# A change to a kernel

A Trainium2 kernel in Tile. Each change is traced through the code before it is run; then its result is given, and at the end why.

## The inputs

From the reference program:

~~~python
D_MODEL = 1024
BATCH = 1
SEQ = 1024
DEPTH = 1
N_MEM = 256
D_MIX = D_MODEL
RET_WIDTH = D_MIX // 2
RET_HEADS = 4
RET_HEAD_DIM = RET_WIDTH // RET_HEADS
POOL_WIDTH = D_MIX - RET_WIDTH
POOL_WINDOWS = (2, 4, 8, 16)
POOL_GROUP = POOL_WIDTH // len(POOL_WINDOWS)
IN_COLS = 4 * RET_WIDTH + POOL_WIDTH
CHUNK = 128
ROPE_BASE = 10000.0
XA_HEADS = 4
XA_HEAD_DIM = D_MODEL // XA_HEADS
D_FF = ((8 * D_MODEL // 3 + 255) // 256) * 256
CONV_WIDTH = 3
EPS = 1e-6
DEPTH_2 = 2
N_A_LAYERS = DEPTH_2 // 2
N_B_LAYERS = DEPTH_2 - N_A_LAYERS
HEAD_DIM = 128
GDN_HEADS = D_MODEL // HEAD_DIM
GDN_DK = HEAD_DIM
GDN_DV = HEAD_DIM
GDN_WIDTH = GDN_HEADS * HEAD_DIM
CONV_K = 4
CHUNK_2 = 64
FOX_HEADS = D_MODEL // HEAD_DIM
FOX_WIDTH = FOX_HEADS * HEAD_DIM
Q_BLOCK = 128
_drawn_inputs = setup_inputs
def setup_inputs(seed=0):
    out = dict(first_inputs(seed))
    for name, value in second_inputs(seed + 1).items():
        if name != "x":
            out[name + "_2"] = value
    return out
def setup_inputs(seed=0):
    import zlib
    import numpy as np
    out = dict(_drawn_inputs(seed))
    spreads = {}
    factors = {'ret_gn_g': 5.262,
     'xa_norm_g': 8.0,
     'mem_norm_g': 8.0,
     'ffn_norm_g': 3.037,
     'ffn_conv_b': 6.038,
     'kv_k_norm_2': 3.038,
     'fox_q_norm_2': 4.098}
    for name, (base, spread) in spreads.items():
        noise = np.random.default_rng([zlib.crc32(name.encode()), seed]).standard_normal(out[name].shape)
        drawn = base * np.exp(spread * noise) if base else spread * noise
        out[name] = __import__('jax').numpy.asarray(drawn.astype(out[name].dtype))
    for name, factor in factors.items():
        out[name] = (out[name] * factor).astype(out[name].dtype)
    return out
~~~

## The kernel

This version passes the check below. Parts that the changes do not touch are left out, as marked.

~~~python
import heapq
from contextlib import ExitStack, nullcontext
import numpy as np
import concourse.bass as bass
import concourse.tile as tile
from concourse import mybir
from concourse._compat import with_exitstack
F32 = mybir.dt.float32
F32R = mybir.dt.float32r
I32 = mybir.dt.int32
AF = mybir.ActivationFunctionType
ALU = mybir.AluOpType
# ... lines 13 to 16 left out
S = 1024
D = 1024
NKT = 8
# ... lines 20 to 26 left out
def _consts():
# ... lines 28 to 35 left out
    for h in range(4):
        lg = np.log1p(-(2.0 ** (-5.0 - h)))
        diff = p[None, :] - p[:, None]
        r[:, R_DMAT + h * 128:R_DMAT + (h + 1) * 128] = np.where(diff >= 0, np.exp(lg * np.maximum(diff, 0)), 0.0) * kscale
# ... lines 40 to 49 left out
for _n, _k in (("mix_norm_g", 8), ("ret_gn_g", 4), ("pool_scale", 4), ("xa_norm_g", 8), ("mem_norm_g", 8),
               ("ffn_norm_g", 8), ("final_norm_g", 8), ("gdn_pre_norm_2", 8), ("gdn_o_norm_2", 1),
               ("gdn_post_norm_2", 8), ("kv_norm_2", 8), ("kv_k_norm_2", 1), ("fox_pre_norm_2", 8),
               ("fox_q_norm_2", 1), ("ffn_conv_b", 44)):
    P1[_n] = (_o, _k)
    _o += _k
P1_COLS = _o
POOL_ORDER = (3, 2, 1, 0)
VZ = [("v", 0), ("z", 0), ("v", 1), ("v", 2), ("v", 3), ("z", 1), ("z", 2), ("z", 3)]
# ... lines 59 to 65 stand in the diff
        b.append((name, 0, 8, c0, 128, gain))
    for ft in range(8):
        full("xa_wkv", ft * 128)
    for cg in range(4):
        for half in range(2):
            b.append(("xa_wkv", half * 512, 4, 1024 + cg * 256, 256, None))
    for h in range(4):
        for part in (2, 3, 0, 1):
            full("w_in", part * 512 + h * 128)
# ... lines 75 to 77 left out
        for ft in range(8):
            full(name, ft * 128)
    for ft in range(4, 8):
# ... lines 81 to 84 left out
    for i, n in DOWN:
        for ft in range(8):
            b.append(("ffn_w_down", i * 128, n, ft * 128, 128, None))
# ... lines 88 to 92 left out
    for r0 in (0, 512):
        for cb in range(4):
            b.append(("gdn_w_out_2", r0, 4, cb * 256, 256, None))
    for ft in range(8):
# ... lines 97 to 103 left out
    for cg in range(4):
        for half in range(2):
            b.append(("fox_w_out_2", half * 512, 4, cg * 256, 256, None))
# ... lines 107 to 132 left out
T = dict(xw=6, nr0=2, nrm=2, gq0=10, gat0=1, gat1=3, gk1=1, gk2=7, gq=6, gq2=1, gk0=1, b0s=12, b1s=13, b0=12, b1=10,
# ... lines 134 to 138 left out
def tile_block(ctx, tc, t, out, dbg=None, stop=99):
    nc = tc.nc
    dbg = dbg or {}
    def dump(name, src, sub=None):
        if name in dbg:
            dst = dbg[name] if sub is None else sub(dbg[name])
            nc.sync.dma_start(out=dst, in_=src)
    mm = nc.tensor.matmul
    const = ctx.enter_context(tc.tile_pool(name="const", bufs=1))
    wp = ctx.enter_context(tc.tile_pool(name="wp", bufs=1))
    ab = ctx.enter_context(tc.tile_pool(name="ab", bufs=1))
    tiny = ctx.enter_context(tc.tile_pool(name="tiny", bufs=1))
    dram = ctx.enter_context(tc.tile_pool(name="dram", bufs=1, space=DRAM))
    ps_ctx = ctx.enter_context(ExitStack())
    psg = ps_ctx.enter_context(tc.tile_pool(name="psg", bufs=4, space=PSUM))
    psm = ps_ctx.enter_context(tc.tile_pool(name="psm", bufs=4, space=PSUM))
    def pg(shape=(128, 512)):
        return psg.tile(list(shape), F32, tag="g", name="g")
# ... lines 157 to 160 left out
    strict = cst[:, C_STRICT:C_TRI]
    tri = cst[:, C_TRI:C_NEG]
    par = const.tile([128, 3, 128], F32, name="par")
    warm = const.tile([128, 1], F32, name="warm")
    nc.vector.memset(warm, 0.0)
    nc.scalar.activation(out=warm, in_=warm, func=AF.Square)
    nc.sync.dma_start(out=par, in_=t["params"])
    def prm(name, k=0, n=1):
        o = P1[name][0] + k
# ... lines 170 to 177 stand in the diff
    wq = _blocks()
    wnext = [0, 0]
    wready, wdma = {}, {}
    held_back = {"ffn_w_up"}
    LOOK = 2
    def wload(i):
        _, _, nk, _, ncols, gain = wq[i]
        pool, bufs = (p0, 4) if i < 16 else (wp, 2)
        raw = pool.tile([128, nk, ncols], F32, tag="wraw", name="wraw", bufs=bufs)
        with tc.issue_after(wdma[i - 1].ins) if 0 < i < 20 else nullcontext():
            wdma[i] = nc.sync.dma_start(out=raw, in_=t["w_blocks"][i][:, :nk * ncols].rearrange("p (k c) -> p k c", k=nk))
        hi, lo = [wp.tile([128, nk, ncols], F32R, tag=nm, name=nm, bufs=3) for nm in ("whi", "wlo")]
        wsplit(hi, lo, raw, nk, gain)
        wready[i] = hi, lo
# ... lines 192 to 199 stand in the diff
        pair = wp.tile([128, 8, 2, n], F32R, tag="wpair", name="wpair")
        wsplit(pair[:, :, 0], pair[:, :, 1], raw, 8, gain)
        return pair
    def wtake(held=0):
        i = wnext[0]
        wnext[0] += 1
        wahead(i + LOOK + 1 - held)
        return wready.pop(i)
    def wahead(n):
        while wnext[1] < min(n, len(wq)) and wq[wnext[1]][0] not in held_back:
            wload(wnext[1])
            wnext[1] += 1
    def gemm_ft(consume, nk=NKT, act=None, order=None):
        whi, wlo = wtake()
        hi, lo = act or (ahi, alo)
        ps = [pg(), pg()]
        order = order or range(nk)
        for kt in order:
            for hf in range(2):
                c = slice(hf * 512, (hf + 1) * 512)
                mm(ps[hf], whi[:, kt, :], hi[kt][:, c], start=(kt == order[0]), stop=False)
                mm(ps[hf], whi[:, kt, :], lo[kt][:, c], start=False, stop=False)
            for hf in range(2):
                c = slice(hf * 512, (hf + 1) * 512)
# ... lines 224 to 231 stand in the diff
            if kt == 5 and mid is not None:
                mid()
            mm(ps, whi[:, kt], ahi[kt][:, c], start=(kt == 0), stop=False)
# ... lines 235 to 243 stand in the diff
                                                 op0=ALU.mult, op1=ALU.subtract)
    def rsqrt(y, ss, scale, eps):
        p, n = y.shape
        x = tiny.tile([p, n], F32, tag="rs_x", name="rs_x", bufs=4)
        a = tiny.tile([p, n], F32, tag="rs_a", name="rs_a", bufs=4)
        v = nc.vector
        v.tensor_scalar(x, ss, scale, eps, op0=ALU.mult, op1=ALU.add)
        v.tensor_scalar(y.bitcast(I32), x.bitcast(I32), -0.5, float(0x5F3759DF), op0=ALU.mult, op1=ALU.add)
        for _ in range(3):
# ... lines 253 to 260 left out
    up_d = dram.tile([AHEAD, 128, 2, 512], F32, name="up_d")
# ... lines 262 to 276 left out
        ps = pm((n, 128))
# ... lines 278 to 281 left out
    def token_sums(acc, n=8):
        ss = tiny.tile([128, 8], F32, tag="tsum", name="tsum", bufs=3)
        for a in range(0, n, 4):
            w = min(4, n - a)
            ps = pm((128, w, 128))
            for j in range(w):
                nc.tensor.transpose(ps[:, j], acc[:, (a + j) * 128:(a + j + 1) * 128], ident)
            nc.vector.tensor_reduce(out=ss[:, a:a + w], in_=ps, axis=AX.X, op=ALU.add)
        return ss[:, :n]
    def rope_tables(pool):
# ... lines 292 to 315 left out
        nc.scalar.activation(out=sinx, in_=ang, func=AF.Sin, scale=rc[:, R_SIGN:R_SIGN + 1])
        nc.scalar.activation(out=cos, in_=red, func=AF.Sin, scale=-1.0, bias=halfpi)
    rtc = ctx.enter_context(ExitStack())
# ... lines 319 to 324 left out
    with tc.tile_pool(name="p0", bufs=1, reuse_waits="tile") as p0:
# ... lines 326 to 332 left out
        def squares(acc, src, first, n):
            if first:
                nc.scalar.activation(out=acc, in_=src, func=AF.Square)
                return
            sq = p0.tile([128, n], F32, tag=f"sq{n}", name="sq", bufs=2)
            nc.scalar.activation(out=sq, in_=src, func=AF.Square)
            nc.gpsimd.tensor_tensor(acc, acc, sq, op=ALU.add)
        def load_mem(k):
            nc.sync.dma_start(out=memt[:, k:k + 2], in_=t["mem_t"][k * 128:(k + 2) * 128].rearrange("(k p) m -> p k m", p=128))
            for kt in (k, k + 1):
                last = split(mhi[:, kt], mlo[:, kt], memt[:, kt], scale=prm("mem_norm_g", kt))
            return last
        def load_x(kt):
            x = p0.tile([128, S], F32, tag="x", name="x", bufs=3)
            nc.sync.dma_start(out=x, in_=t["x_t"][kt * 128:(kt + 1) * 128])
            split(ahi[kt], alo[kt], x, scale=prm("mix_norm_g", kt))
            squares(xacc, x, kt == 0, S)
        def norm_of(acc, r, rb, n, row):
            rsqrt(r, token_sums(acc, n), 1.0 / D, EPS)
            to_rows(r, row, p0)
            nc.sync.dma_start(out=rb, in_=row.to_broadcast([128, n * 128]))
        kst = p0.tile([128, 8, 256], F32, name="kst")
        vst = p0.tile([128, 2, 1024], F32, name="vst")
        def wk_ft(ft):
            whi, wlo = wtake()
            ps = pg((128, 256))
# ... lines 359 to 363 left out
        def wv_cg(cg):
            ps = [pg((128, 256)), pg((128, 256))]
            for half in range(2):
                whi, wlo = wtake()
# ... lines 368 to 374 left out
            for b in range(2):
                nc.scalar.activation(out=vst[:, b, cg * 256:(cg + 1) * 256], in_=ps[b], func=AF.Copy, scale=rm[:, b:b + 1])
# ... lines 377 to 380 left out
        for ft in range(8):
# ... lines 382 to 392 left out
        for kt in range(8):
# ... lines 394 to 398 left out
        dump("kst", kst)
        dump("vst", vst)
        dump("h0", ahi[3].bitcast(F32))
    with tc.tile_pool(name="p1", bufs=1, reuse_waits="tile") as p1:
# ... lines 403 to 405 left out
        def rope(dst):
            def consume(hf, ps):
# ... lines 408 to 414 left out
            return consume
        def normed(dst, off):
            def consume(hf, ps):
                v.tensor_tensor(dst[:, off + hf * 512:off + (hf + 1) * 512], ps, rxb[:, hf * 512:(hf + 1) * 512], op=ALU.mult)
            return consume
        def ret_gemm(h):
            vT = p1.tile([128, S], F32, tag="vT", name="vT")
            gs = p1.tile([128, PAD + S], F32, tag="gs", name="gs", bufs=2)[:, PAD:]
            gemm_ft(lambda hf, ps: nc.scalar.copy(vT[:, hf * 512:(hf + 1) * 512], ps))
# ... lines 424 to 436 left out
        def retention(h, tiles):
# ... lines 438 to 445 left out
            for src, dst, sc in ((kT, kN, rc[:, R_ZETA + h:R_ZETA + h + 1]), (vT, vN, None)):
                for a in range(2):
                    ps = pm((128, 4, 128))
                    for j in range(4):
                        n = a * 4 + j
                        nc.tensor.transpose(ps[:, j], src[:, n * 128:(n + 1) * 128], ident)
                    if sc is None:
                        v.tensor_tensor(dst[:, a * 4:a * 4 + 4], ps,
                                        rx[:, a * 4:a * 4 + 4].unsqueeze(2).to_broadcast([128, 4, 128]), op=ALU.mult)
                    else:
                        nc.scalar.activation(out=dst[:, a * 4:a * 4 + 4], in_=ps, func=AF.Copy, scale=sc)
            st = p1.tile([128, 8, 128], F32, tag="vT", name="st")
            sT = p1.tile([128, 8, 128], F32, tag="sT", name="sT")
            for a in range(2):
# ... lines 460 to 469 left out
                for j in range(4):
                    n = a * 4 + j
                    if n == 0:
                        v.tensor_copy(st[:, 1], pk[:, 0])
# ... lines 474 to 478 left out
            for a in range(2):
# ... lines 480 to 487 left out
                sq = p1.tile([128, 512], F32, tag="m1", name="sq", bufs=2)
# ... lines 489 to 493 left out
            for a in range(2):
# ... lines 495 to 500 left out
                v.scalar_tensor_tensor(out=yraw[h][:, c], in0=ps.rearrange("p a b -> p (a b)"),
                                       scalar=prm("ret_gn_g", h), in1=gs[:, c], op0=ALU.mult, op1=ALU.mult)
        def pool_gemm(g):
# ... lines 504 to 508 left out
            while step < w:
# ... lines 510 to 516 left out
            v.scalar_tensor_tensor(out=pl[:, 16:], in0=cur[:, PAD + 16:], scalar=1.0 / w, in1=u[:, PAD + 16:],
                                   op0=ALU.mult, op1=ALU.subtract)
            v.tensor_tensor(pl[:, :16], cur[:, PAD:PAD + 16], cnt, op=ALU.mult)
            v.tensor_tensor(pl[:, :16], pl[:, :16], u[:, PAD:PAD + 16], op=ALU.subtract)
            split(plhi, pllo, pl)
            return plhi, pllo
        def pool_out(g, pl):
            for hf in range(2):
# ... lines 525 to 529 left out
                nc.scalar.activation(out=yraw[4 + g][:, c], in_=ps, func=AF.Copy, scale=prm("pool_scale", g))
# ... lines 531 to 534 left out
        raw = p1.tile([128, 4, 128], F32, tag="m1", name="pwraw", bufs=2)
        nc.sync.dma_start(out=raw, in_=t["pool_w"][0].rearrange("g c d -> c g d"))
        split(pwhi, pwlo, raw)
        for g in POOL_ORDER:
            pool_out(g, pool_gemm(g))
        for kt in (0, 1, 2, 3, 7, 6, 5, 4):
            for hf in range(2):
                c = slice(hf * 512, (hf + 1) * 512)
                split(ahi[kt][:, c], alo[kt][:, c], yraw[kt][:, c])
            dump("ycat", yraw[kt], lambda d: d[kt])
    rtc.close()
    res_ctx = ctx.enter_context(ExitStack())
    res = res_ctx.enter_context(tc.tile_pool(name="res", bufs=1, reuse_waits="tile"))
    def new_acc(tag="acc", pool=None):
        return (pool or res).tile([128, S], F32, tag=tag, name=tag)
    def add_square(acc, first, src, c, sq=None):
        if sq is None:
            sq = acc[:, c] if first else res.tile([128, 512], F32, tag="sq", name="sq", bufs=2)
        nc.scalar.activation(out=sq, in_=src, func=AF.Square)
        if not first:
            nc.gpsimd.tensor_tensor(acc[:, c], acc[:, c], sq, op=ALU.add)
    def row_bcast(dst, col):
        for a in range(2):
# ... lines 558 to 561 left out
            nc.scalar.copy(dst[:, a * 512:(a + 1) * 512], ps.rearrange("p a b -> p (a b)"))
    def norm_stat(acc, hf):
        ss = tiny.tile([128, 4], F32, tag="hss", name="hss", bufs=2)
        r = tiny.tile([128, 4], F32, tag="hr", name="hr", bufs=2)
        ps = pm((128, 4, 128))
        for j in range(4):
            nc.tensor.transpose(ps[:, j], acc[:, hf * 512 + j * 128:hf * 512 + (j + 1) * 128], ident)
        nc.vector.tensor_reduce(out=ss, in_=ps, axis=AX.X, op=ALU.add)
        rsqrt(r, ss, 1.0 / D, EPS)
        yield
        ps = pm((128, 4, 128))
        for j in range(4):
            mm(ps[:, j], r[:, j:j + 1].to_broadcast([128, 128]), ident, start=True, stop=True)
        yield ps.rearrange("p a b -> p (a b)")
    def residual_add(ft, hf, ps, acc, sq=None):
        c = slice(hf * 512, (hf + 1) * 512)
        nc.vector.tensor_tensor(xT[ft][:, c], ps, xT[ft][:, c], op=ALU.add)
        if acc is not None:
            add_square(acc, ft == 0, xT[ft][:, c], c, sq)
    def split_x(gain):
        for kt in range(8):
            for hf in range(2):
                c = slice(hf * 512, (hf + 1) * 512)
                last = split(ahi[kt][:, c], alo[kt][:, c], xT[kt][:, c], scale=gain[:, kt:kt + 1])
        return last
    acc = new_acc()
    xT = [res.tile([128, S], F32, tag=f"xT{i}", name=f"xT{i}") for i in range(8)]
    for ft in range(8):
        nc.sync.dma_start(out=xT[ft], in_=t["x_t"][ft * 128:(ft + 1) * 128])
        gemm_ft(lambda hf, ps: residual_add(ft, hf, ps, acc), order=(0, 1, 2, 3, 7, 6, 5, 4))
        dump("x1", xT[ft], lambda d: d[ft])
    if stop <= 1:
        return
    with tc.tile_pool(name="p3", bufs=1, reuse_waits="tile") as p3:
        for ft in range(4):
            nc.sync.dma_start(out=x1_d[ft], in_=xT[ft])
        split_x(prm("xa_norm_g", 0, 8))
        ss = token_sums(acc)
# ... lines 600 to 603 left out
        def xa_query(ft):
            q[ft] = [p3.tile([128, S], F32R, tag=nm, name=nm, bufs=3) for nm in ("qhi", "qlo")]
            def consume(hf, ps):
                c = slice(hf * 512, (hf + 1) * 512)
                split(q[ft][0][:, c], q[ft][1][:, c], ps)
            gemm_ft(consume)
        def xa_load(h):
            kv[h] = []
            raw = p3.tile([128, 2, 2, 256], F32, tag="phi", name="kvraw", bufs=2)
            for i, (nm, src) in enumerate((("k", kt_d[:, 2 * h:2 * h + 2]), ("v", v_d[:, :, h * 256:(h + 1) * 256]))):
                hi, lo = [p3.tile([128, 2, 256], F32R, tag=nm + o, name=nm + o, bufs=2) for o in ("hi", "lo")]
                nc.sync.dma_start(out=raw[:, i], in_=src)
                split(hi, lo, raw[:, i])
                kv[h] += [hi, lo]
        def xa_scores(h, hf):
            p = p3.tile([128, 4, 256], F32, tag="p", name="p", bufs=2)
            mx = tiny.tile([128, 4], F32, tag="mx", name="mx", bufs=2)
            sm = tiny.tile([128, 4], F32, tag="sm", name="sm", bufs=2)
            n0 = hf * 4
            khi, klo = kv[h][:2]
            for a in range(2):
# ... lines 625 to 634 left out
                nc.vector.tensor_reduce(out=mx[:, c2], in_=ps, axis=AX.X, op=ALU.max)
                nc.vector.scalar_tensor_tensor(out=mx[:, c2], in0=mx[:, c2], scalar=-1.0,
                                               in1=r16[:, n0 + a * 2:n0 + a * 2 + 2], op0=ALU.mult, op1=ALU.mult)
                for j in range(2):
                    i = a * 2 + j
                    nc.scalar.activation(out=p[:, i], in_=ps[:, j], func=AF.Exp, scale=r16[:, n0 + i:n0 + i + 1],
# ... lines 641 to 645 left out
        def xa_values(h, hf, p):
            phi, plo = [p3.tile([128, 2, 512], F32R, tag=nm, name=nm, bufs=2) for nm in ("phi", "plo")]
            for mb in range(2):
# ... lines 649 to 651 left out
                split(phi[:, mb], plo[:, mb], ps.rearrange("p a b -> p (a b)"))
            c = slice(hf * 512, (hf + 1) * 512)
            vhi, vlo = kv[h][2:]
            for fb in range(2):
                kt = 2 * h + fb
                ps = pg()
# ... lines 658 to 662 left out
                if kt < 4:
                    nc.scalar.copy(xT[kt][:, c], ps)
                else:
                    split(ahi[kt][:, c], alo[kt][:, c], ps)
# ... lines 667 to 669 left out
        ps = {}
        for h in range(4):
# ... lines 672 to 680 left out
            elif h == 2:
# ... lines 682 to 685 left out
                for kt in range(4):
                    for hf in range(2):
                        c = slice(hf * 512, (hf + 1) * 512)
                        split(ahi[kt][:, c], alo[kt][:, c], xT[kt][:, c])
                    nc.sync.dma_start(out=xT[kt], in_=x1_d[kt])
# ... lines 691 to 694 left out
        acc = new_acc()
        def xo_put(ft, hf, ps):
            residual_add(ft, hf, ps, acc)
            c = slice(hf * 512, (hf + 1) * 512)
            nc.sync.dma_start(out=x2_d[ft, :, c], in_=xT[ft][:, c])
        mano = ctx.enter_context(ExitStack())
        mano.enter_context(tc.manual_schedule(engines={mybir.EngineType.PE}))
        for ft in range(4):
            gemm_ft(lambda hf, ps: xo_put(ft, hf, ps))
        for ft in range(4, 7):
            half_ft(wtake(), 0, lambda hf, ps: xo_put(ft, hf, ps))
    gfp = const.tile([128, 8], F32, name="gfp")
    gf2 = const.tile([128, 8], F32, name="gf2")
    nc.vector.tensor_tensor(gf2, prm("final_norm_g", 0, 8), prm("final_norm_g", 0, 8), op=ALU.mult)
    nc.vector.tensor_tensor(gfp, prm("final_norm_g", 0, 8), prm("gdn_pre_norm_2", 0, 8), op=ALU.mult)
    v = nc.vector
    stc = ExitStack()
    stp = stc.enter_context(tc.tile_pool(name="stp", bufs=1, side="right", reuse_waits="tile"))
    op = {}
    for nm in ("B11", "B21", "T2"):
        op[nm] = [stp.tile([128, 4, 512], F32R, name=nm + x) for x in "hl"]
    for i, nm in enumerate(("T1", "T3", "B22", "T4")):
        op[nm] = [x[:, 2 * i:2 * i + 2].rearrange("p a (b c) -> p (a b) c", b=2) for x in (ahi_t, alo_t)]
    raws, units, ups = {}, {}, {}
    first_up = next(i for i, x in enumerate(wq) if x[0] == "ffn_w_up")
    h0, h1 = slice(0, 512), slice(512, 1024)
    def two():
        return stp.tile([128, 2, 512], F32, tag="two", name="two")
    def up_raw(n, pool, tag):
# ... lines 724 to 731 stand in the diff
        g.tensor_tensor(rv[:, 0], rg[:, 0], rv[:, 0], op=ALU.subtract)
        g.tensor_tensor(sm[:, 0], rv[:, 1], rv[:, 0], op=ALU.subtract)
        raws[j] = rg, rv, sm
    UNITS = [(0, j) for j in range(AHEAD)] + [(1, 0), (1, 1), (2, 0), (3, 0), (3, 1)]
    for j in range(2, AHEAD):
        UNITS += [(1, j)] + ([(3, j - 1)] if j > 2 else []) + [(2, j)]
    for j in range(AHEAD, NFF):
        UNITS += [(0, j), (1, j), (3, j - 1), (2, j)]
    UNITS.append((3, NFF - 1))
    made = [0]
    def up_make(n=1):
        for u, j in UNITS[made[0]:made[0] + n]:
            made[0] += 1
            hi, lo = units[u, j] = [wp.tile([128, 2, 4, 128], F32R, tag=nm, name=nm, bufs=3) for nm in ("whi", "wlo")]
            if u == 0 and j < AHEAD:
# ... lines 747 to 753 stand in the diff
            elif u == 2:
                split(hi[:, 0], lo[:, 0], rv[:, 0])
                if j == 0:
                    split(hi[:, 1], lo[:, 1], raws[1][1][:, 0])
            else:
                split(hi[:, 0], lo[:, 0], rg[:, 0])
                split(hi[:, 1], lo[:, 1], rv[:, 1])
                del raws[j]
            if u == 1:
                (nc.vector if j < 2 else nc.gpsimd).tensor_tensor(rg[:, 0], rg[:, 1], sm[:, 0], op=ALU.subtract)
    PROD = {1: ("B11", 0, 0), 2: ("B21", 0, 1), 3: ("B22", 3, 0), 4: ("T4", 3, 1), 5: ("T1", 1, 1), 6: ("T2", 1, 0),
            7: ("T3", 2, 0)}
# ... lines 766 to 771 stand in the diff
        more = {} if start else {"skip_group_check": True}
        for k in range(4):
            if k == 1 and mid is not None:
                mid()
            mm(ps, whi[:, k], hi[:, k], start=(start and k == 0), stop=False, **more)
            mm(ps, whi[:, k], lo[:, k], start=False, stop=False, **more)
# ... lines 778 to 872 stand in the diff
        v.scalar_tensor_tensor(out=c, in0=a[:, 1:1 + S], scalar=par[:, 1, 44 + j:45 + j], in1=c, op0=ALU.mult, op1=ALU.add)
        v.scalar_tensor_tensor(out=c, in0=a[:, 0:S], scalar=par[:, 1, j:j + 1], in1=c, op0=ALU.mult, op1=ALU.add)
        return c
    def new_a():
        a = p4.tile([128, 2 + S], F32, tag="a", name="a", bufs=4)
        nc.gpsimd.memset(a[:, :2], 0.0)
        return a
    def keep(nm, bufs, ps, more=None):
        x = p4.tile([128, 512], F32, tag=nm, name=nm, bufs=bufs)
        if more is None:
            nc.scalar.copy(x, ps)
        else:
            v.tensor_tensor(x, ps, more, op=ALU.add)
        return x
    def gates(j):
        u = ups[j]
        u["g"] = g = conv(j, u["ag"])
        nc.scalar.activation(out=g, in_=g, func=AF.Silu)
    def values(j):
        u = ups.pop(j)
        c = conv(NFF + j, u["av"])
        v.tensor_tensor(u["g"], u["g"], c, op=ALU.mult)
        nc.sync.dma_start(out=hid_d[j], in_=u["g"])
    def p12(j):
        u = ups[j] = {"X": pg(), "ag": new_a()}
        product(u["X"], 1, j, True)
        P1 = keep("P1", 1, u["X"])
        y = pg()
        product(y, 2, j, True)
        v.tensor_tensor(u["ag"][:, 2:514], y, P1, op=ALU.add)
    def p6(j, U2=None):
        if j >= AHEAD:
            u = ups[j]
            product(u["X"], 6, j, False)
            u["U2"] = keep("U2", 2, u["X"])
            return
        u = ups[j] = {}
        if U2 is None:
            U2 = p4.tile([128, 512], F32, tag="U2", name="U2", bufs=2)
            nc.sync.dma_start(out=U2, in_=up_d[j, :, 0])
        ps = pg()
        product(ps, 6, j, True)
        u["U2"] = U2
        v.tensor_tensor(U2, ps, U2, op=ALU.add)
    def p5(j):
        u = ups[j]
        if j < AHEAD:
            u["X"] = pg()
        product(u["X"], 5, j, j < AHEAD)
        u["W"] = keep("W", 2, u["X"], u["U2"] if j < AHEAD else None)
    def p7(j):
        u = ups[j]
        u["Y"] = pm()
        product(u["Y"], 7, j, True)
    def c22(j):
        u = ups[j]
        u["av"] = new_a()
        v.tensor_tensor(u["av"][:, 514:], u["Y"], u["W"], op=ALU.add)
    def p3(j):
        u = ups[j]
        product(u["X"], 3, j, False)
        if j < AHEAD:
            u["ag"] = new_a()
            nc.sync.dma_start(out=u["ag"][:, 2:514], in_=up_d[j, :, 1])
            v.tensor_tensor(u["ag"][:, 514:], u["X"], u["U2"], op=ALU.add)
        else:
            nc.scalar.copy(u["ag"][:, 514:], u["X"])
        gates(j)
    def p4_(j):
        u = ups[j]
# ... lines 943 to 948 stand in the diff
    for j in range(2):
        p6(j, both[:, j])
# ... lines 951 to 976 stand in the diff
            up_make()
        if j < NFF:
            p6(j)
            up_make()
        if j > 2:
            p3(j - 1)
        if j < NFF:
            p5(j)
        if j > 2:
            p4_(j - 1)
            up_make()
        if j < NFF:
            p7(j)
            c22(j)
            up_make()
    assert made[0] == len(UNITS)
    p4c.close()
    stc.close()
    for i in range(first_up, first_up + 2 * NFF):
        wdma[i] = wdma[first_up - 1]
    wnext[:] = [first_up + 2 * NFF] * 2
    res_ctx = ctx.enter_context(ExitStack())
    res = res_ctx.enter_context(tc.tile_pool(name="res", bufs=1, reuse_waits="tile"))
    res2 = res_ctx.enter_context(tc.tile_pool(name="res2", bufs=1, reuse_waits="tile"))
    acc, acc2 = new_acc(), new_acc("acc2", res2)
    xT = [res.tile([128, S], F32, tag=f"xT{i}", name=f"xT{i}") for i in range(8)]
    hpc = ExitStack()
    hp = hpc.enter_context(tc.tile_pool(name="hp", bufs=1, side="right", reuse_waits="tile"))
    def hidden(i, hi, lo):
        raw = hp.tile([128, S], F32, tag="hraw", name="hraw", bufs=3)
        nc.sync.dma_start(out=raw, in_=hid_d[i])
        split(hi, lo, raw)
    def down_last(ft, hf, ps):
        c = slice(hf * 512, (hf + 1) * 512)
        sq = None if ft == 0 else res.tile([128, 512], F32, tag="sq", name="sq", bufs=2)
        residual_add(ft, hf, ps, acc, sq)
        nc.sync.dma_start(out=x4_d[ft, :, c], in_=xT[ft][:, c])
        if ft == 0:
            nc.scalar.activation(out=acc2[:, c], in_=xT[0][:, c], func=AF.Square, scale=prm("final_norm_g"))
        else:
            v.scalar_tensor_tensor(out=acc2[:, c], in0=sq, scalar=gf2[:, ft:ft + 1], in1=acc2[:, c], op0=ALU.mult, op1=ALU.add)
    def six(first):
        tiles = [[hp.tile([128, S], F32R, tag=f"h{x}{k}", name=f"h{x}") for x in "hl"] for k in range(6)]
        for k, (hi, lo) in enumerate(tiles):
            if k == 3:
                wahead(wnext[0] + 3)
            hidden(first + k, hi, lo)
        return [x[0] for x in tiles], [x[1] for x in tiles]
    man = ExitStack()
    man.enter_context(tc.manual_schedule(engines={mybir.EngineType.SP}))
    wahead(wnext[0] + 2)
    g1 = six(0)
    for ft in range(8):
        nc.sync.dma_start(out=xT[ft], in_=x2_d[ft])
        gemm_ft(lambda hf, ps: residual_add(ft, hf, ps, None), nk=6, act=g1)
        hidden(6 + ft, ahi[ft], alo[ft])
    g3 = six(14)
    for ft in range(8):
        gemm_ft(lambda hf, ps: residual_add(ft, hf, ps, None))
    for k in (6, 7):
# ... lines 1037 to 1044 stand in the diff
        dump("x3", xT[ft], lambda d: d[ft])
    if stop <= 3:
        return
    ps_ctx.close()
    psx = ctx.enter_context(ExitStack())
    psm = psx.enter_context(tc.tile_pool(name="psm2", bufs=6, space=PSUM, reuse_waits="tile"))
    psg = psx.enter_context(tc.tile_pool(name="psg2", bufs=2, space=PSUM, reuse_waits="tile"))
    side = []
    clock = [0, 0]
    def spawn(gen, delay=0):
        clock[1] += 1
        heapq.heappush(side, (clock[0] + delay, clock[1], gen))
    def tick(limit=None):
        while side and side[0][0] <= clock[0]:
            _, k, gen = heapq.heappop(side)
            d = next(gen, None)
            if d is not None:
# ... lines 1062 to 1065 left out
    def drain():
        while side:
# ... lines 1068 to 1071 left out
    def gemm_half(w, hf, consume, kts, cols=None, bank=pg, po=None, part=(0, 8)):
# ... lines 1073 to 1076 left out
        for i, kt in list(enumerate(kts))[slice(*part)]:
            mm(po, whi[:, i, cs], ahi[kt][:, c], start=(i == 0), stop=False)
            mm(po, whi[:, i, cs], alo[kt][:, c], start=False, stop=False)
            mm(po, wlo[:, i, cs], ahi[kt][:, c], start=False, stop=(i == len(kts) - 1))
            if i % 2 == 1 and i < len(kts) - 1:
                step()
        if consume is None:
            return po
        consume(hf, po)
        step()
    K8 = list(range(8))
    def gemm_full(put, bank=pg):
        w = wtake()
        for hf in range(2):
            gemm_half(w, hf, put, K8, bank=bank)
    def gemm_few(w, hf, n, bank=pg):
        c = slice(hf * 512, (hf + 1) * 512)
        ps = bank()
        for kt in range(8):
            both = w[:, kt].rearrange("p a b -> p (a b)")
            if kt % 2 == 0:
                mm(ps[:2 * n], both, ahi[kt][:, c], start=(kt == 0), stop=False)
                mm(ps[:n], w[:, kt, 0], alo[kt][:, c], start=False, stop=False)
            else:
                mm(ps[:n], w[:, kt, 0], alo[kt][:, c], start=False, stop=False)
                mm(ps[:2 * n], both, ahi[kt][:, c], start=False, stop=(kt == 7))
# ... lines 1103 to 1106 left out
        ps = pm((128, 4, 2, n))
# ... lines 1108 to 1113 left out
    p6c, r0c, atc, prep = [ctx.enter_context(ExitStack()) for _ in range(4)]
    r0 = r0c.enter_context(tc.tile_pool(name="r0", bufs=1, side="right", reuse_waits="tile"))
    p5c = ExitStack()
    p5 = p5c.enter_context(tc.tile_pool(name="p5", bufs=1, side="right", reuse_waits="tile"))
# ... lines 1118 to 1123 left out
    def ab_half(hf):
        ps = gemm_few(wab, hf, 16, pm)
        abT[hf] = p5.tile([32, 512], F32, tag="abT", name="abT", bufs=2)
        nc.scalar.copy(abT[hf], ps)
        step()
    psk = [[None] * 2 for _ in range(2)]
    w = wtake()
    for hf in range(2):
        ab_half(hf)
        psk[0][hf] = gemm_half(w, hf, None, K8)
    st = p5.tile([128, 16], F32, name="st")
    abc = r0.tile([128, 8, 16], F32, name="abc")
    def norms():
        nonlocal normed
        v.tensor_scalar(st[:, :8], token_sums(acc), 1.0 / D, EPS, op0=ALU.mult, op1=ALU.add)
        s2 = token_sums(acc2)
        v.tensor_scalar(s2, s2, 1.0 / D, None, op0=ALU.mult)
        v.scalar_tensor_tensor(out=st[:, 8:], in0=st[:, :8], scalar=EPS, in1=s2, op0=ALU.mult, op1=ALU.add)
        rsqrt(rft, st, 1.0, 0.0)
# ... lines 1143 to 1150 left out
    w = wtake()
    for hf in range(2):
        psk[1][hf] = gemm_half(w, hf, None, K8, bank=pm)
    w = wtake()
    psk1 = gemm_half(w, 0, None, K8, bank=pm)
    while not normed:
        step()
    p5c.close()
    res_ctx.close()
    pat = atc.enter_context(tc.tile_pool(name="pat", bufs=1, side="right", reuse_waits="tile"))
    p7 = prep.enter_context(tc.tile_pool(name="p7", bufs=1, side="right", reuse_waits="tile"))
    xa, *sp = [p7.tile([128, 8, 8], F32, name=nm) for nm in ("xa", "sp0", "sp1", "sp2")]
# ... lines 1163 to 1166 left out
    ghi, glo = [p7.tile([128, 8, 8], F32R, name=nm) for nm in ("ghi", "glo")]
    p7.tile([128, 2, 4, 128], F32R, tag="rg", name="rg", bufs=2)
    for nm in ("e", "at"):
        p7.tile([128, 8, 128], F32, tag=nm, name=nm)
# ... lines 1171 to 1176 left out
    def softplus(dst, x, tmp):
        e, w, l = tmp
        v.scalar_tensor_tensor(out=e, in0=x, scalar=-1.0, in1=x, op0=ALU.mult, op1=ALU.max)
        nc.scalar.activation(out=e, in_=e, func=AF.Exp, scale=-1.0)
# ... lines 1181 to 1188 left out
    def gates():
# ... lines 1190 to 1194 left out
        nc.scalar.activation(out=bt, in_=abh[:, 8:16], func=AF.Exp, scale=-1.0)
# ... lines 1196 to 1198 left out
        split(ghi, glo, gcol["g"])
# ... lines 1200 to 1203 left out
        ps = pm((128, 2, 64))
# ... lines 1205 to 1209 left out
    def conv_taps(c, ci, a):
        nc.scalar.activation(out=c, in_=a[:, 3:], func=AF.Copy, scale=par[:, 2, 92 + ci:93 + ci])
        for tap, col in ((2, par[:, 2, 68 + ci:69 + ci]), (1, par[:, 2, 44 + ci:45 + ci]), (0, par[:, 1, 88 + ci:89 + ci])):
            v.scalar_tensor_tensor(out=c, in0=a[:, tap:tap + S], scalar=col, in1=c, op0=ALU.mult, op1=ALU.add)
    def conv_in(pool, bufs=2):
# ... lines 1215 to 1217 left out
    def conv_put(a):
        def consume(hf, ps):
            v.tensor_tensor(a[:, 3 + hf * 512:3 + (hf + 1) * 512], ps, rtb[:, hf * 512:(hf + 1) * 512], op=ALU.mult)
        return consume
    def row_sums(ss, src, dst=None):
        for a in range(2):
            ps = pm((128, 4, 128))
            for j in range(4):
                n = a * 4 + j
                nc.tensor.transpose(ps[:, j], src[:, n * 128:(n + 1) * 128], ident)
            if dst is not None:
                kt = p7.tile([128, 4, 128], F32, tag="kt", name="kt", bufs=2)
                v.tensor_copy(kt, ps)
                nc.sync.dma_start(out=dst[a * 4:a * 4 + 4].rearrange("n s d -> s n d"), in_=kt)
            for j in range(4):
                sq = p7.tile([128, 128], F32, tag="sq", name="sq", bufs=1)
                nc.scalar.activation(out=sq, in_=ps[:, j], func=AF.Square, accum_out=ss[:, a * 4 + j:a * 4 + j + 1])
    kqs, es = {}, {}
    def gdn_k(h, a):
# ... lines 1237 to 1240 left out
        for x in range(2):
            s4 = slice(x * 4, x * 4 + 4)
            rg = p7.tile([128, 2, 4, 128], F32R, tag="rg", name="rg", bufs=2)
            for j in range(4):
                nc.scalar.activation(out=rg[:, 0, j], in_=tri, func=AF.Copy, scale=ghi[:, h, x * 4 + j:x * 4 + j + 1].bitcast(F32))
            v.tensor_tensor(rg[:, 1], tri.unsqueeze(1).to_broadcast([128, 4, 128]),
# ... lines 1247 to 1249 left out
            mm(ps, strict_r, rg[:, 0], start=True, stop=False)
            mm(ps, strict_r, rg[:, 1], start=False, stop=True)
# ... lines 1252 to 1261 left out
        for n in range(8):
            nc.scalar.activation(out=e[:, n], in_=e[:, n], func=AF.Copy, scale=b[:, n:n + 1])
        v.tensor_copy(gcol["kd"][:, h], e[:, :, 127])
    def gdn_q(h, a):
        kq, e = kqs.pop(h), es.pop(h)
# ... lines 1267 to 1273 left out
        at = p7.tile([128, 8, 128], F32, tag="at", name="at")
# ... lines 1275 to 1288 left out
    def solve_base(g4):
        A, X, T = [p7.tile([128, 32, 32], F32, tag=nm, name=nm) for nm in ("A", "X", "T")]
# ... lines 1291 to 1302 left out
    def solve_rest(h):
# ... lines 1304 to 1312 left out
        ps = pm((128, 8, 32))
# ... lines 1314 to 1319 left out
        ps = pm((128, 8, 32))
# ... lines 1321 to 1327 left out
        lo, hi = slice(0, 64), slice(64, 128)
        yield T["sr3"]
        ps = pm((128, 8, 64))
# ... lines 1331 to 1334 left out
        ps = pm((128, 8, 64))
# ... lines 1336 to 1354 left out
    def z_put(h, pool, tag="z"):
        def consume(hf, ps):
# ... lines 1357 to 1396 left out
    def gdn_loop(g):
# ... lines 1398 to 1402 left out
            at = lp.tile([128, 4, 128], F32, tag="at", name="at", bufs=2)
# ... lines 1404 to 1434 left out
        for n in range(8):
# ... lines 1436 to 1438 left out
            W = lp.tile([128, 4, 128], F32, tag="W", name="W")
# ... lines 1440 to 1480 left out
            sq = lp.tile([128, 128], F32, tag="sq", name="sq")
# ... lines 1482 to 1497 left out
        for hf in range(2):
# ... lines 1499 to 1524 left out
    lp = lpc.enter_context(tc.tile_pool(name="lp", bufs=1, reuse_waits="tile"))
# ... lines 1526 to 1537 left out
    for hf in range(2):
# ... lines 1539 to 1544 left out
    py = pyc.enter_context(tc.tile_pool(name="py", bufs=1, side="right", reuse_waits="tile"))
    yT = [py.tile([128, S], F32, tag=f"y{i}", name=f"y{i}") for i in range(8)]
    acys = [py.tile([128, 512], F32, name=f"acy{hf}") for hf in range(2)]
    def out_put(ft, add):
        def consume(hf, ps):
# ... lines 1550 to 1554 left out
            acc = acys[hf]
# ... lines 1556 to 1558 left out
            sq = py.tile([128, 512], F32, tag="sq", name="sq")
# ... lines 1560 to 1574 left out
        begun.append((w, gemm_half(w, 1, None, K8, bank=pg if i < 2 else pm, part=(0, 4))))
    while len(ended) < 2:
        step()
    for ft in range(8):
# ... lines 1579 to 1585 left out
    p9 = p9c.enter_context(tc.tile_pool(name="p9", bufs=1, side="right", reuse_waits="tile"))
    def col_sums(dst, acc):
        ps = pm((128, 4, 128))
# ... lines 1589 to 1592 left out
    def post(hf, acy):
# ... lines 1594 to 1601 left out
        for ft in range(6):
# ... lines 1603 to 1606 left out
        rb = p9.tile([128, 512], F32, tag="rb", name="rb", bufs=2)
        ps = pm((128, 4, 128))
# ... lines 1609 to 1622 left out
        for ft in range(8):
# ... lines 1624 to 1640 left out
    for ft in range(8):
# ... lines 1642 to 1656 left out
        return pool.tile(list(shape), dt, tag=tag or name, name=name or tag, **({"bufs": bufs} if bufs else {}))
# ... lines 1658 to 1664 left out
    def fox_kq(kind, h):
        raw = ft_([128, S], F32, tag="raw", name="raw", bufs=2)
        ss = ft_([128, 8], F32, tag="fss", name="fss", bufs=2)
        def stat(hf, sq):
# ... lines 1669 to 1684 left out
            hi, lo = hilo(kind, h)
# ... lines 1686 to 1692 left out
        def consume(hf, ps):
            sq = ft_([128, 512], F32, tag="sq", name="sq", bufs=3)
# ... lines 1695 to 1698 left out
    def fox_v(h):
        hi, lo = hilo("v", h)
# ... lines 1701 to 1709 left out
        def consume(hf, ps):
            raw = ft_([128, 512], F32, tag="sq", name="vraw", bufs=3)
# ... lines 1712 to 1714 left out
    def fox_z(h):
        tag = {4: "qh0", 5: "ql0", 6: "kh0", 7: "fk"}.get(h)
        def consume(hf, ps):
# ... lines 1718 to 1839 left out
        ps = pm((128, 2, 64))
# ... lines 1841 to 1858 left out
        ps = gemm_few(wf, hf, 8)
# ... lines 1860 to 1865 left out
    for w, put in first:
# ... lines 1867 to 1874 left out
    for w, put in first:
# ... lines 1876 to 1882 left out
    def fox_head(h, kinds):
        for kind in kinds:
            put = fox_v(h) if kind == "v" else fox_kq(kind, h)
# ... lines 1886 to 1888 left out
    def fox_gate(h):
        put = fox_z(h)
        w = wtake()
        for hf in range(2):
# ... lines 1893 to 1907 left out
        for hf in range(2):
# ... lines 1909 to 1980 left out
~~~

## The check

Each version is built for the chip and then run in the instruction-level simulator with its race detector on. The run must end, and the outputs must be finite and agree with the reference within bounds. A version can fail by a data race, a semaphore race, a deadlock, NaN or inf, wrong values, a read of memory that it has not written, or a refusal by the build. The simulator fills memory that was never written with NaN and refuses most reads of bytes that still belong to an earlier tile. Tile gives a tile its slot at its first write; tiles of one tag take their slots in the order in which the code first writes them, while other ready work may be reordered; a deadlock over slots is found when the kernel is built. The race detector takes semaphore waits and drains, with what follows from them, as order. Queue order serves between TensorE's matmuls and transposes, except in the row-tile case below; on another engine it does not order a compute instruction's write after an earlier compute instruction's read, whatever the distance. It also counts as data races, when nothing orders them, two engines on one PSUM bank and 32-partition quadrant, reads included; two matmuls from different row tiles of one tiling mode into one bank and quadrant; and two Pool instructions in which different Q7 cores both read or both write the same 16 partitions, the cores being counted from each operand's start partition. A wait on an engine's compute instruction covers its earlier compute instructions. Most reads of SBUF or PSUM bytes last written under another tensor's name are refused, padding included.

## Change 1, to the kernel above

~~~diff
--- before.py
+++ after.py
@@ -59,7 +59,7 @@
 Z_IN = {2: (0,), 3: (1,), 4: (2,), 5: (3,)}
 Z_END = (4, 7, 5, 6)
 DOWN = ((0, 6), (6, 8), (14, 8))
-AHEAD = 6
+AHEAD = 10
 def _blocks():
     b = []
     def full(name, c0, gain=None):
@@ -170,8 +170,8 @@
         return par[:, 0, o:o + n]
     ahi_t = ab.tile([128, NKT, S], F32R, name="ahi_t")
     alo_t = ab.tile([128, NKT, S], F32R, name="alo_t")
-    ahi = [ahi_t[:, kt, :] for kt in range(NKT)]
-    alo = [alo_t[:, kt, :] for kt in range(NKT)]
+    ahi = ahi_ = [ahi_t[:, kt, :] for kt in range(NKT)]
+    alo = alo_ = [alo_t[:, kt, :] for kt in range(NKT)]
     alog = const.tile([128, 8], F32, name="alog")
     dtb = const.tile([128, 8], F32, name="dtb")
     fb = const.tile([128, 8], F32, name="fb")
@@ -192,8 +192,7 @@
     def wsplit(hi, lo, raw, nk, gain):
         if gain is not None:
             nc.gpsimd.tensor_tensor(raw, raw, prm(gain, 0, nk).unsqueeze(2).to_broadcast(list(raw.shape)), op=ALU.mult)
-        nc.scalar.copy(hi, raw)
-        nc.vector.tensor_sub(lo, raw, hi.bitcast(F32))
+        split(hi, lo, raw)
     def few_load(name, n, gain=None):
         raw = wp.tile([128, 8, n], F32, tag="wraw", name="fraw", bufs=2)
         nc.sync.dma_start(out=raw, in_=t[name].rearrange("p (k c) -> p k c", k=8))
@@ -224,8 +223,9 @@
                 mm(ps[hf], wlo[:, kt, :], hi[kt][:, c], start=False, stop=(kt == order[-1]))
         for hf in range(2):
             consume(hf, ps[hf])
-    def half_ft(w, hf, consume, mid=None):
+    def half_ft(w, hf, consume, mid=None, act=None):
         whi, wlo = w
+        ahi, alo = act or (ahi_, alo_)
         c = slice(hf * 512, (hf + 1) * 512)
         ps = pg()
         for kt in range(8):
@@ -235,9 +235,18 @@
             mm(ps, whi[:, kt], alo[kt][:, c], start=False, stop=False)
             mm(ps, wlo[:, kt], ahi[kt][:, c], start=False, stop=(kt == 7))
         consume(hf, ps)
+    late_ones = None
+    def late():
+        while late_ones:
+            lo, src, hi = late_ones.pop()
+            nc.vector.tensor_sub(lo, src, hi.bitcast(F32))
     def split(hi, lo, src, scale=None):
         if scale is None:
             a = nc.scalar.copy(hi, src)
+            if late_ones is not None:
+                late()
+                late_ones.append((lo, src, hi))
+                return
             return a, nc.vector.tensor_sub(lo, src, hi.bitcast(F32))
         a = nc.scalar.activation(out=hi, in_=src, func=AF.Copy, scale=scale)
         return a, nc.vector.scalar_tensor_tensor(out=lo, in0=src, scalar=scale, in1=hi.bitcast(F32),
@@ -724,8 +733,11 @@
         raw = pool.tile([128, 2, 4, 128], F32, tag=tag, name="r" + tag, bufs=2)
         nc.sync.dma_start(out=raw, in_=t["w_blocks"][n].rearrange("p (h k c) -> p h k c", h=2, k=4))
         return raw
-    def up_load(j):
-        rg, rv = up_raw(first_up + 2 * j, wp, "wraw"), up_raw(first_up + 2 * j + 1, stp, "rv")
+    def up_get(j):
+        raws[j] = up_raw(first_up + 2 * j, wp, "wraw"), up_raw(first_up + 2 * j + 1, stp, "rv")
+    def up_sums(j):
+        late()
+        rg, rv = raws[j]
         sm = stp.tile([128, 2, 4, 128], F32, tag="sm", name="sm")
         g = nc.vector if j < 2 else nc.gpsimd
         g.tensor_tensor(sm[:, 1], rv[:, 0], rv[:, 1], op=ALU.add)
@@ -747,7 +759,8 @@
                 split(hi, lo, up_raw(first_up + 2 * j, wp, "wraw"))
                 continue
             if j not in raws:
-                up_load(j)
+                up_get(j)
+                up_sums(j)
             rg, rv, sm = raws[j]
             if u < 2:
                 split(hi, lo, (rg, sm)[u])
@@ -766,6 +779,7 @@
     def product(ps, n, j, start, mid=None):
         nm, u, half = PROD[n]
         hi, lo = op[nm]
+        late()
         if (n, j) == (7, 1):
             j, half = 0, 1
         whi, wlo = [x[:, half] for x in units[u, j]]
@@ -778,95 +792,6 @@
             mm(ps, wlo[:, k], hi[:, k], start=False, stop=(k == 3), **more)
     def put(nm, k, x):
         split(op[nm][0][:, k], op[nm][1][:, k], x)
-    xo = lambda ft: lambda hf, ps: xo_put(ft, hf, ps)
-    man = ExitStack()
-    man.enter_context(tc.manual_schedule(engines={mybir.EngineType.DVE, mybir.EngineType.Activation, mybir.EngineType.Pool}))
-    half_ft(wtake(), 0, xo(7))
-    stat = norm_stat(acc, 0)
-    rb = two()[:, 0]
-    held = []
-    def put_later(nm, k, x):
-        nc.scalar.copy(op[nm][0][:, k], x)
-        late()
-        held.append((op[nm][1][:, k], x, op[nm][0][:, k]))
-    def late():
-        while held:
-            lo, x, hi = held.pop()
-            v.tensor_sub(lo, x, hi.bitcast(F32))
-    def b1(k):
-        v.scalar_tensor_tensor(out=xT[k][:, h0], in0=xT[k][:, h0], scalar=prm("ffn_norm_g", k), in1=rb, op0=ALU.mult, op1=ALU.mult)
-        put_later("B11" if k < 4 else "B21", k % 4, xT[k][:, h0])
-    def diff(k):
-        nc.scalar.activation(out=xT[k][:, h1], in_=xT[k][:, h1], func=AF.Copy, scale=prm("ffn_norm_g", k))
-        v.scalar_tensor_tensor(out=xT[k][:, h1], in0=xT[k + 4][:, h1], scalar=prm("ffn_norm_g", k + 4), in1=xT[k][:, h1],
-                               op0=ALU.mult, op1=ALU.subtract)
-    def first_norm():
-        nc.scalar.copy(rb, next(stat))
-        b1(0)
-        b1(1)
-    half_ft(wtake(), 1, xo(4), lambda: next(stat))
-    half_ft(wtake(), 1, xo(5), first_norm)
-    up_make()
-    b1(2)
-    b1(3)
-    late()
-    half_ft(wtake(), 1, xo(6), lambda: b1(4))
-    up_make()
-    b1(5)
-    b1(6)
-    diff(0)
-    half_ft(wtake(), 1, xo(7), lambda: b1(7))
-    late()
-    up_make()
-    for ft in range(8):
-        dump("x2", xT[ft], lambda d: d[ft])
-    stat = norm_stat(acc, 1)
-    rb1 = acc[:, h0]
-    def t2(k):
-        v.tensor_tensor(xT[k][:, h1], xT[k][:, h1], rb1, op=ALU.mult)
-        v.tensor_tensor(xT[k][:, h0], xT[k][:, h1], xT[k][:, h0], op=ALU.add)
-        put_later("T2", k, xT[k][:, h0])
-    def norms2():
-        for k in range(4):
-            b22 = xT[k + 4][:, h1]
-            v.scalar_tensor_tensor(out=b22, in0=b22, scalar=prm("ffn_norm_g", k + 4), in1=rb1, op0=ALU.mult, op1=ALU.mult)
-            t1 = res.tile([128, 512], F32, tag="sq", name="t1", bufs=2)
-            v.tensor_tensor(t1, b22, xT[k][:, h0], op=ALU.subtract)
-            put_later("T1", k, t1)
-        late()
-    def ahead(j, mid=None):
-        X, y, st = pg(), pg(), two()
-        product(X, 1, j, True)
-        nc.scalar.copy(st[:, 0], X)
-        if j == 1:
-            nc.scalar.copy(rb1, next(stat))
-        product(y, 2, j, True, mid)
-        v.tensor_tensor(st[:, 1], y, st[:, 0], op=ALU.add)
-        nc.sync.dma_start(out=up_d[j], in_=st)
-    ahead(0, lambda: next(stat))
-    for k in (1, 2, 3):
-        diff(k)
-    up_make()
-    ahead(1)
-    up_make()
-    t2(0)
-    t2(1)
-    ahead(2)
-    up_make()
-    t2(2)
-    t2(3)
-    late()
-    ahead(3)
-    for k in range(4):
-        put("T3", k, xT[k][:, h1])
-    up_make()
-    ahead(4)
-    up_make()
-    ahead(5)
-    up_make()
-    norms2()
-    for k in range(4):
-        put("B22", k, xT[k + 4][:, h1])
     def conv(j, a):
         c = p4.tile([128, S], F32, tag="c", name="c", bufs=3)
         nc.scalar.activation(out=c, in_=a[:, 2:], func=AF.Identity, scale=par[:, 2, j:j + 1], bias=prm("ffn_conv_b", j))
@@ -943,6 +868,94 @@
         product(u["Y"], 4, j, False)
         v.tensor_tensor(u["av"][:, 2:514], u["Y"], u["U2"], op=ALU.add)
         values(j)
+    xo = lambda ft: lambda hf, ps: xo_put(ft, hf, ps)
+    man = ExitStack()
+    man.enter_context(tc.manual_schedule(engines={mybir.EngineType.DVE, mybir.EngineType.Activation, mybir.EngineType.Pool}))
+    half_ft(wtake(), 0, xo(7))
+    stat = norm_stat(acc, 0)
+    rb = two()[:, 0]
+    late_ones = []
+    def b1(k):
+        v.scalar_tensor_tensor(out=xT[k][:, h0], in0=xT[k][:, h0], scalar=prm("ffn_norm_g", k), in1=rb, op0=ALU.mult, op1=ALU.mult)
+        put("B11" if k < 4 else "B21", k % 4, xT[k][:, h0])
+    def diff(k):
+        nc.scalar.activation(out=xT[k][:, h1], in_=xT[k][:, h1], func=AF.Copy, scale=prm("ffn_norm_g", k))
+        v.scalar_tensor_tensor(out=xT[k][:, h1], in0=xT[k + 4][:, h1], scalar=prm("ffn_norm_g", k + 4), in1=xT[k][:, h1],
+                               op0=ALU.mult, op1=ALU.subtract)
+    def first_norm():
+        nc.scalar.copy(rb, next(stat))
+        b1(0)
+        b1(1)
+    half_ft(wtake(), 1, xo(4), lambda: next(stat))
+    half_ft(wtake(), 1, xo(5), first_norm)
+    up_make()
+    b1(2)
+    b1(3)
+    late()
+    half_ft(wtake(), 1, xo(6), lambda: b1(4))
+    up_make()
+    b1(5)
+    b1(6)
+    late()
+    half_ft(wtake(), 1, xo(7), lambda: b1(7))
+    up_make()
+    late()
+    for ft in range(8):
+        dump("x2", xT[ft], lambda d: d[ft])
+    stat = norm_stat(acc, 1)
+    rb1 = acc[:, h0]
+    def t2(k):
+        v.tensor_tensor(xT[k][:, h1], xT[k][:, h1], rb1, op=ALU.mult)
+        v.tensor_tensor(xT[k][:, h0], xT[k][:, h1], xT[k][:, h0], op=ALU.add)
+        put("T2", k, xT[k][:, h0])
+    def norm2(k):
+        b22 = xT[k + 4][:, h1]
+        v.scalar_tensor_tensor(out=b22, in0=b22, scalar=prm("ffn_norm_g", k + 4), in1=rb1, op0=ALU.mult, op1=ALU.mult)
+        t1 = res.tile([128, 512], F32, tag="sq", name="t1", bufs=2)
+        v.tensor_tensor(t1, b22, xT[k][:, h0], op=ALU.subtract)
+        put("T1", k, t1)
+    def ahead(j, mid=None):
+        X, y, st = pg(), pg(), two()
+        product(X, 1, j, True)
+        nc.scalar.copy(st[:, 0], X)
+        if j == 1:
+            nc.scalar.copy(rb1, next(stat))
+        product(y, 2, j, True, mid)
+        v.tensor_tensor(st[:, 1], y, st[:, 0], op=ALU.add)
+        nc.sync.dma_start(out=up_d[j], in_=st)
+    ahead(0, lambda: next(stat))
+    for k in range(4):
+        diff(k)
+    up_make()
+    ahead(1)
+    t2(0)
+    up_make()
+    ahead(2)
+    t2(1)
+    up_make()
+    t2(2)
+    ahead(3)
+    t2(3)
+    up_make()
+    for k in range(4):
+        put("T3", k, xT[k][:, h1])
+    ahead(4)
+    for k in range(4):
+        norm2(k)
+        if k == 1:
+            ahead(5)
+            up_make()
+    for j in range(6, AHEAD):
+        for k in ((0, 1) if j == 6 else (2, 3) if j == 7 else ()):
+            put("B22", k, xT[k + 4][:, h1])
+        if j > 7:
+            up_sums(j - 8)
+        if j in (7, 8):
+            up_get(j - 7)
+        ahead(j)
+        up_make()
+    up_make()
+    late()
     both = two()
     for j in range(2):
         nc.sync.dma_start(out=both[:, j], in_=up_d[j, :, 0])
@@ -951,26 +964,32 @@
     for j in range(2):
         p7(j)
     up_make()
-    for j in range(2):
-        ups[j]["X"] = pg()
-        product(ups[j]["X"], 5, j, True)
-    up_make()
     for k in range(4):
         v.tensor_tensor(xT[k + 4][:, h0], xT[k + 4][:, h0], xT[k][:, h0], op=ALU.subtract)
         put("T4", k, xT[k + 4][:, h0])
+    for j in range(2):
+        X, W = pg(), xT[j][:, h1]
+        ups[j]["X"] = X
+        product(X, 5, j, True)
+        v.tensor_tensor(W, X, ups[j]["U2"], op=ALU.add)
+        v.tensor_tensor(W, ups[j]["Y"], W, op=ALU.add)
+        nc.sync.dma_start(out=up_d[j, :, 0], in_=W)
+    up_make()
+    up_make()
+    late()
+    late_ones = None
+    man.close()
     res_ctx.close()
     p4c = ExitStack()
     p4 = p4c.enter_context(tc.tile_pool(name="p4", bufs=1, reuse_waits="tile"))
     for j in range(2):
-        ups[j]["W"] = keep("W", 2, ups[j]["X"], ups[j]["U2"])
-        c22(j)
-    up_make()
+        ups[j]["av"] = new_a()
+        nc.sync.dma_start(out=ups[j]["av"][:, 514:], in_=up_d[j, :, 0])
     for j in range(2):
         p3(j)
     for j in range(2):
         p4_(j)
     up_make()
-    man.close()
     for j in range(2, NFF + 1):
         if AHEAD <= j < NFF:
             p12(j)
@@ -1037,8 +1056,11 @@
         hidden(14 + k, ahi[k], alo[k])
     man.close()
     g3 = g3[0] + ahi[6:], g3[1] + alo[6:]
-    for ft in range(8):
+    for ft in range(7):
         gemm_ft(lambda hf, ps: down_last(ft, hf, ps), act=g3)
+    w = wtake()
+    for hf in range(2):
+        half_ft(w, hf, lambda hf, ps: down_last(7, hf, ps), act=g3)
     split_x(gfp)
     hpc.close()
     for ft in range(8):
~~~

### Trace

1. Hunks in order.
 - `AHEAD` goes 6 → 10, so `up_d` becomes [10,128,2,512] in DRAM and `UNITS` is reordered.
 - `ahi_`/`alo_` alias the activation lists.
 - `wsplit` calls `split`.
 - `half_ft` gains `act`.
 - `late_ones` moves into `split`: while it is a list, the `lo` subtraction is queued.
 - `up_load` becomes `up_get` (DMAs into tags `wraw`, `rv`) and `up_sums` (tag `sm`).
 - `product` calls `late()`.
 - The ahead section moves below the `p4_` definitions, with four more `ahead` calls.
 - W for j=0,1 is formed in `xT[j][:, h1]`, stored to `up_d[j, :, 0]` and reloaded into `av[:, 514:]`.
 - `man` closes earlier.
 - The last down tile uses two `half_ft` calls.

2. Names. `late_ones = None` is set in `tile_block`; `split` and `late` only read it, so the later `[]` and `None` rebind the same variable. With None, `while late_ones` ends at once. `conv`, `new_a`, `keep` refer to `p4` only when called, after `p4` is opened.

3. Is a queued `lo` ever read by a matmul before it is traced? `product` flushes before its first `mm`. `half_ft` does not flush, and its weights now pass through `split`. Call the block of `half_ft(wtake(), 0, xo(7))` i. That take loads up to i+2 before the list exists. Take i+1 loads i+3 with its `lo` queued. Take i+2 loads i+4, and that `split` runs `late()`, which writes i+3's `lo`; i+4's is queued and goes out at `b1(0)`. Block i+3 is consumed at `xo(6)`, i+4 at the last `xo(7)`. The next name, `ffn_w_up`, is in `held_back`. Every weight `lo` precedes its matmul.

4. Is a queued source overwritten first? At most one entry is pending.
 - `norm2`: `t1` has two buffers; `norm2(2)` takes the slot of `norm2(0)`, whose `lo` went out in `norm2(1)`'s `put`.
 - `sm` has one buffer: unit (1,0) queues a read of sm(0), and `up_sums(1)` would write sm(1). Its first line is `late()`, so the read is traced first.
 - `if u == 1` writes `rg[:, 0]`, while the pending read is of `sm`.
 - `t2(k)` rewrites `xT[k][:, h0]`, whose B11 `lo` went out during the `b1` calls.
 - W writes `xT[j][:, h1]`; T3's last `lo` went out in `ahead(4)`'s `product`.
 Tile then orders the accesses it traced.

5. Unit counter. `UNITS` starts (0,0)…(0,9), (1,0), (1,1), (2,0), (3,0), (3,1), (1,2), (2,2). Calls 1 and 2 stand between the `half_ft`s and call 3 after the last of them, giving (0,0)–(0,2). Call 4 follows `ahead(0)`, 5 `ahead(1)`/`t2(0)`, 6 `t2(1)`, 7 `t2(3)`, 8 `ahead(5)`. Calls 9–12 end trips j=6..9 and make (0,8), (0,9), (1,0), (1,1); call 13 makes (2,0). Each `ahead(j)` finds (0,j): `ahead(5)` uses call 6, `ahead(9)` call 10. Call 14 after `p7` makes (3,0), 15 and 16 after W make (3,1) and (1,2), 17 after `p4_` makes (2,2). The main loop at j=2 formerly began after 13 calls with 11+2 units, also ending at (2,2). The loop then makes 2+7·3+12·4+1 calls with NFF=22, and the slice caps the count at 87=4·22−1, satisfying the assert.

6. `whi`/`wlo`, three buffers. After call 3: (0,0),(0,1),(0,2). Call 4 needs (0,0) free, and `ahead(0)` precedes it. Middle: after call 9, (0,7),(0,8). After call 13: (1,0),(1,1),(2,0), all three slots. `p7(0)` and `p7(1)`, the latter mapped to unit (2,0) half 1, precede (3,0), so a slot frees. (3,1) and (1,2) follow both product-5 calls, which end (1,0) and (1,1). `wlo` gets its slot later than `whi`, but in the same tile order.

7. `wraw`, two buffers, is the new interleaving: (0,8), get0, (0,9), get1. get0 stays live until unit (3,0). Can get1 obtain a slot? At j=8 `up_sums(0)` runs `late()`, tracing the last read of (0,9)'s raw before `up_get(1)`; that slot is then free while get0 keeps the other. Under strict rotation get1 would instead wait on get0, and `up_sums(1)` on the in-order DVE would precede (3,0): a cycle. Tile's scheduler takes slots from a free pool, which avoids the cycle. `up_get(2)` at call 16 finds get0's `wraw` and `rv` released: (3,0)'s two subtractions were flushed by T4's first `put`, at the latest.

8. Arithmetic of the moved parts. `diff(k)` for all four precedes `t2`; `rb1` is copied in `ahead(1)` before `t2(0)`. T3 reads `xT[k][:, h1]` after `t2`; `norm2` reads `xT[k][:, h0]`, which holds T2. B22 puts at j=6,7 follow all `norm2`. The earlier order of values is kept. T1, T3, B22, T4 lie in `ahi_t`/`alo_t` pairs 0–1, 2–3, 4–5, 6–7, all written after the last `half_ft` reading them.

9. W. X is product 5, U2 is `both[:, j]`, Y is product 7: W = X+U2, then Y+W, the former `c22` sum. Each addition has one PSUM input, within the Trainium skill's PSUM limit of one tensor input from PSUM for a VectorE instruction. Y and X are read between accumulations, each after a `product` that has ended with `stop=(k == 3)`; the same page says that the hardware allows a synchronised read of a partial sum in the middle of a group. The bank dependency orders PE against DVE.

10. DRAM reuse. `up_d[j, :, 0]` was read into `both` and is then overwritten with W; `p3` reads only `up_d[j, :, 1]`. For j=2..9, `p6` reads slot 0, which no W touches. `av[:, 514:]` comes from the DMA, `av[:, 2:514]` from `p4_`, columns 0–1 from `memset`: 1026 columns all written. `xT` is released only after the W store.

11. PSUM slots. Each `ahead` takes two `g` tiles and ends them. X0 and X1 hold two of four until `p3`; Y0 and Y1 hold two `psm` slots. `ag0`, `ag1`, `av0`, `av1` fill tag `a` exactly.

12. Last down tile. `g3` has 6+2 entries, and `half_ft` runs kt 0..7 with start at 0 and stop at 7. One `wtake` feeds both halves; `down_last(7, hf, ps)` covers both, as `gemm_ft` did.

13. Weighing. No uninitialised `lo`, stale source or lost unit was found. The riskiest access is get1's `wraw` slot out of rotation; the `late()` in `up_sums(0)` ahead of `up_get(1)`, with free-pool allocation, closes it. The remaining risk is a build-time slot deadlock. The forecast is a pass.

Verdict before the run: it passes the check (chance of passing: 77 in 100).

### Result

The version passed the check. It also gave the right result on a Trainium2 chip.

## Why change 1 passed

A near version deadlocked:

~~~text
DeadlockException: Deadlock detected!
Tile rrv_5658 (needed by I-5659, InstDMACopy from kernel.py::734) is waiting for a slot of tag 'rv' of pool 'stp' (bufs=2); all of that tag's slots are held by rrv_5415, rrv_5459.
Tile rwraw_5656 (needed by I-5657, InstDMACopy from kernel.py::734) is waiting for a slot of tag 'wraw' of pool 'wp' (bufs=2); all of that tag's slots are held by rwraw_5413, rwraw_5457.
Tile sm_5496 (needed by I-5497, InstTensorTensor from kernel.py::742) is waiting for a slot of tag 'sm' (without tag= or offset=, a tile's tag is its name) of pool 'stp' (bufs=1); all of that tag's slots are held by sm_5453.
[cut]
~~~

From that version to this one:

~~~diff
--- before.py
+++ after.py
@@ -737,4 +737,5 @@
         raws[j] = up_raw(first_up + 2 * j, wp, "wraw"), up_raw(first_up + 2 * j + 1, stp, "rv")
     def up_sums(j):
+        late()
         rg, rv = raws[j]
         sm = stp.tile([128, 2, 4, 128], F32, tag="sm", name="sm")
~~~

The break point is tag `sm`, which has one buffer. Unit (1,0), made by the eleventh `up_make`, runs `split(hi, lo, (rg, sm)[u])`. With `late_ones` a list, the subtraction that reads sm of j=0 is only queued. In the next trip, j=9, `up_sums(1)` writes sm of j=1 on `nc.vector`, and DVE stands under `manual_schedule`, so it keeps the code's order. The added `late()` puts the queued read in front of that write, so sm of j=0 can be released.

The near version lacks only that `late()`. Its next flush would come in `ahead(9)`'s `product`, behind the `sm` write on the same engine: the write waits for the slot, and the read that frees the slot stands behind the write. The message fits this: `sm_5496`, needed by an `InstTensorTensor`, waits while `sm_5453` holds the only slot; likely these are j=1 and j=0. The `rrv` and `rwraw` waits are likely `up_get(2)` held up downstream: the two holders of each tag are likely the pairs of j=0 and j=1, whose later units cannot run.

The rule comes from the code (`stp` opened with `bufs=1`, manual order) and the message: a tile's slot frees only after its last access, and an access queued behind the next first write cannot come. A build-time deadlock gives no program; the passing version also ran right on the chip.

The trace in hindsight. The forecast was right. Step 4 decided it: unit (1,0) queues a read of sm(0), `up_sums(1)` would write sm(1), and "Its first line is `late()`". The unit counts of step 5 recount correctly: 17 calls before the loop, 72 in it, 87 units.

Step 13 is false where it says "The riskiest access is get1's `wraw` slot": the near version stops at `sm`, and there two `rwraw` tiles, likely get0 and get1, already hold both slots without that `late()`. Step 7's free-pool reading is thereby likely confirmed. The pass settles step 13's doubt about a build-time slot deadlock. Steps 3 and 5 rest in part on left-out lines (the block list, the definition of `NFF`).

To carry over. When a change defers an instruction that reads a tile of a one-buffer tag, on an engine under manual order, check that the deferred read is issued before the first write of the tag's next tile, not merely before its own result is used.
